# A change to a kernel

A Trainium2 kernel in raw Bass. Each change is traced through the code before it is run; then its result is given, and at the end why.

## The inputs

From the reference program:

~~~python
D_MODEL = 1024
BATCH = 1
SEQ = 2048
DEPTH = 1
DEC_BATCH = 1
DEC_SEQ = 64
PAST_LEN = 1024
CHUNK = 64
A_HEADS = 6
A_HEAD_DIM = 64
A_WIDTH = A_HEADS * A_HEAD_DIM
A_PAST_CHUNKS = 8
A_PAST_ROWS = A_PAST_CHUNKS * CHUNK
A_BAND = A_PAST_ROWS + CHUNK
A_REL_MIN = -(CHUNK - 1)
A_REL_MAX = 128
A_REL_SIZE = A_REL_MAX - A_REL_MIN + 1
ATT_SCALE = A_HEAD_DIM ** -0.5
B_HEADS = 6
B_HEAD_DIM = 64
B_WIDTH = B_HEADS * B_HEAD_DIM
B_GROUPS = 2
B_HPG = B_HEADS // B_GROUPS
B_STATE = 128
B_CONV = 4
B_CONV_DIM = B_WIDTH + 2 * B_GROUPS * B_STATE
SSD_CHUNK = 128
C_GROUPS = 4
C_GROUP_DIM = 64
C_WIDTH = C_GROUPS * C_GROUP_DIM
C_CHUNK = 128
D_MIX = A_WIDTH + B_WIDTH + C_WIDTH
IN_SIZES = (A_WIDTH, A_WIDTH, A_WIDTH, B_WIDTH, B_CONV_DIM, B_HEADS, C_WIDTH, C_WIDTH)
N_IN = 3 * A_WIDTH + B_WIDTH + B_CONV_DIM + B_HEADS + 2 * C_WIDTH
D_FF = 2816
FFN_CONV = 3
DN_ALPHA = (2 * DEPTH) ** 0.25
DN_BETA = (8 * DEPTH) ** -0.25
LN_EPS = 1e-5
RMS_EPS = 1e-5
~~~

The reference program's inputs, by name, type and shape:

~~~text
x_prompt: float32 [1, 2048, 1024]
x_sample: float32 [1, 64, 1024]
cache_attn_k: float32 [1, 1, 512, 6, 64]
cache_attn_v: float32 [1, 1, 512, 6, 64]
state_ssm: float32 [1, 1, 6, 64, 128]
state_ssm_conv: float32 [1, 1, 3, 896]
state_ffn_conv: float32 [1, 1, 2, 5632]
ln_in_g: float32 [1024]
ln_in_b: float32 [1024]
w_in: float32 [1, 1024, 2950]
attn_rel_bias: float32 [1, 6, 192]
ssm_conv_w: float32 [1, 4, 896]
ssm_conv_b: float32 [1, 896]
ssm_dt_bias: float32 [1, 6]
ssm_a_log: float32 [1, 6]
ssm_d: float32 [1, 6]
gmlp_w: float32 [1, 4, 128, 128]
gmlp_b: float32 [1, 4, 128]
mix_norm_g: float32 [1, 1024]
w_out: float32 [1, 1024, 1024]
ln1_g: float32 [1, 1024]
ln1_b: float32 [1, 1024]
ffn_w_in: float32 [1, 1024, 5632]
ffn_conv_w: float32 [1, 3, 5632]
ffn_conv_b: float32 [1, 5632]
ffn_w_out: float32 [1, 2816, 1024]
ln2_g: float32 [1, 1024]
ln2_b: float32 [1, 1024]
~~~

## The kernel

This version passes the check below. Parts that the changes do not touch are left out, as marked.

~~~python
import math
from contextlib import ExitStack
import concourse.bass as bass
from concourse import mybir
F32 = mybir.dt.float32
F32R = mybir.dt.float32r
ALU = mybir.AluOpType
ACT = mybir.ActivationFunctionType
P = 128
D = 1024
KD = D // P
SEQ = 2048
NSMP = 64
ROWS = SEQ + NSMP
NT = SEQ // P
CACHE = 512
HEADS = 6
HD = 64
AW = HEADS * HD
STATE = 128
XBC = AW + 4 * STATE
NXBC = XBC // P
CW = 256
CG = 4
DFF = 2816
# ... lines 26 to 32 left out
G0 = U0 + CW
N_IN = G0 + CW
PFW, PFN, READY = 2 * AW + XBC, 304, 3
HEAD_AT = 206304
# ... lines 37 to 42 stand in the diff
def alone(eng):
    eng.nop(nofuse=True)
def tile_rows(t):
    if isinstance(t, int):
        return slice(t * P, t * P + (NSMP if t == NT else P))
# ... lines 48 to 50 left out
class Place:
    def __init__(self, nc, ctx, stage):
        self.nc, self.ctx, self.stage = nc, ctx, stage
    def sb(self, name, shape, dt=F32):
        return self.ctx.enter_context(self.nc.sbuf_tensor(f"{self.stage}_{name}", shape, dt))
    def here(self):
        return -(-self.nc.sbuf_base // 32) * 32
    def over(self, name, at, shape, dt=F32):
        return self.nc.alloc_sbuf_tensor_at(f"{self.stage}_{name}", shape, dt, offset=at)
    def ps(self, name, shape):
        return self.ctx.enter_context(self.nc.psum_tensor(f"{self.stage}_{name}", shape, F32))
    def sem(self, name):
        return self.nc.alloc_semaphore(f"{self.stage}_{name}")
# ... lines 64 to 74 left out
def project_rows(nc, d):
    d["sbuf_base"] = nc.sbuf_base
    d["steps"] = {name: nc.alloc_sbuf_tensor(f"dt_{name}", [P, NT + 1, HEADS], F32)
                  for name in ("dt", "dta", "ncum", "ecum", "dts", "etot")}
    with nc.cleanup_on_exit(), ExitStack() as ctx:
        m = Place(nc, ctx, "pr")
        cols = [(V0, 512), (V0 + 512, 256), (G0, CW), (DT0, HEADS + CW)]
        at = [0, 512, 768, 1024]
        NW = 1024 + HEADS + CW
# ... lines 84 to 92 left out
        w_hi, w_lo = m.sb("w_hi", [P, KD, NW], F32R), m.sb("w_lo", [P, KD, NW], F32R)
# ... lines 94 to 99 left out
        ident = m.sb("ident", [P, P])
# ... lines 101 to 105 left out
        w_hi_done, w_lo_done = m.sem("w_hi_done"), m.sem("w_lo_done")
# ... lines 107 to 111 left out
        t_done, xt_done, hi_done, lo_done, y_done = m.sem("t_done"), m.sem("xt_done"), m.sem("hi_done"), m.sem("lo_done"), m.sem("y_done")
# ... lines 113 to 115 left out
        y_stored = [m.sem("y_stored0"), m.sem("y_stored1")]
# ... lines 117 to 122 left out
        def tiles(eng, step, then=None, before_last=None, behind_loop=None):
# ... lines 124 to 170 left out
                def load_x(t, p):
                    if isinstance(t, int) and t == NT:
                        pool.dma_start(x[:NSMP, p, :], d["x_sample"]).then_inc(x_loaded[p], 16)
                    else:
                        pool.dma_start(x[:, p, :], d["x_prompt"][tile_rows(t), :]).then_inc(x_loaded[p], 16)
                pool.wait_ge(w_hi_done, 1)
                load_x(1, 1)
                def step(t, p, i):
                    if not isinstance(t, int) or t + 2 <= NT:
                        pool.wait_ge(xg_done, t + 1)
                        alone(pool)
                        load_x(t + 2, p)
# ... lines 183 to 192 left out
                def load_next(k):
                    rows = slice(k * P, (k + 1) * P)
                    pool.dma_start(d["pf_w_raw"][:, k, 0:2 * AW], d["w_in"][rows, 0:2 * AW]).then_inc(next_loaded[k], 16)
                    pool.dma_start(d["pf_w_raw"][:, k, 2 * AW:], d["w_in"][rows, X0:X0 + XBC]).then_inc(next_loaded[k], 16)
# ... lines 197 to 360 left out
def project_features(nc, d):
    NC_, steps = NT + 1, d["steps"]
    with nc.cleanup_on_exit(), ExitStack() as ctx:
# ... lines 364 to 383 left out
        d.update(at_q=at_q, at_k=at_k, at_v=at_v)
# ... lines 385 to 393 left out
        NV = 8 * NXBC
        ident, vec_rows, vecs = m.sb("ident", [P, P]), m.sb("vec_rows", [NV, P]), m.sb("vecs", [P, 8, NXBC])
# ... lines 396 to 400 left out
        w_hi_done, w_lo_done = m.sem("w_hi_done"), m.sem("w_lo_done")
# ... lines 402 to 421 left out
        def groups(eng, step, then=None):
# ... lines 423 to 432 left out
        def rows_of(e, p, half=None):
# ... lines 434 to 497 left out
                def step(g, p, i):
                    if not isinstance(g, int) or g + 2 <= NG:
                        pool.wait_ge(xt_lo_done, g + 1)
                        alone(pool)
                        load_xt(g + 2, p)
# ... lines 503 to 546 left out
                def split_hi(g, p, i):
                    n = width(g)
                    act.wait_ge(xt_loaded[p], 16 * i + (16 if p else 0))
                    wait_if(act, y_done, NM * (g - 1))
                    for part in parts(p):
                        last = act.copy(part(0)[:, :, :n], part()[:, :, :n])
                    last.then_inc(xt_hi_done, 1)
# ... lines 554 to 609 left out
                def split_lo(g, p):
                    n = width(g)
                    dve.wait_ge(xt_hi_done, g + 1)
                    for part in parts(p):
                        last = dve.tensor_tensor(part(1)[:, :, :n], part()[:, :, :n], part(0)[:, :, :n].bitcast(F32), ALU.subtract)
                    last.then_inc(xt_lo_done, 1)
# ... lines 616 to 747 left out
    def block(self, k):
        return (k if k < CACHE // P else NT) if self.smp else self.first() + k
    def key_blocks(self, k, n):
        at = (k if k < CACHE // P else NT) if self.smp else self.first() + k
        return slice(at, at + n) if isinstance(at, int) else bass.ds(at, n)
def attention(nc, d):
    with nc.cleanup_on_exit(), ExitStack() as ctx:
# ... lines 755 to 762 left out
        ident, ident_r = m.sb("ident", [P, P]), m.sb("ident_r", [P, HD], F32R)
# ... lines 764 to 769 left out
        NFIRST, REST = 3, 512
# ... lines 771 to 776 left out
        s_done, biased, ntop_done, exp_done = m.sem("s_done"), m.sem("biased"), m.sem("ntop_done"), m.sem("exp_done")
# ... lines 778 to 780 left out
        o_stored = [m.sem("o_stored0"), m.sem("o_stored1")]
# ... lines 782 to 784 left out
        def tiles(eng, step, before_last=None):
# ... lines 786 to 797 left out
        def heads(eng, step, before_last=None):
# ... lines 799 to 837 left out
                def step(before, cur, after, p):
                    if after is not None and not (isinstance(after.t, int) and after.t == 1):
                        wait_if(sp, s_done, HEADS * cur.t)
                        alone(sp) if not isinstance(cur.t, int) else None
                        load(after, 1 - p)
# ... lines 843 to 865 left out
                def step(before, cur, after, p):
                    if before is not None:
                        store_o(before, 1 - p)
                    if isinstance(cur.t, int) and cur.t == LOOP0 - 1:
                        move_caches()
# ... lines 871 to 921 left out
                def step(prev, cur, nxt, nxt2):
                    if nxt2:
                        add_bias(nxt2)
                    take_rest(cur)
                    if prev:
                        normalise(prev)
# ... lines 928 to 958 left out
                def step(prev, cur, nxt, nxt2):
                    if nxt:
                        exp(nxt)
                    take_pt(cur)
# ... lines 963 to 1019 left out
                def step(prev, cur, nxt, nxt2):
                    if nxt2:
                        score(nxt2)
                    turn(cur)
                    if prev:
                        out(prev)
# ... lines 1026 to 1048 left out
def ssd_and_gmlp(nc, d):
    names = ("w_hi_done", "w_lo_done", "g_mix_loaded", "sq_done", "ms_done", "rms_done", "inv_done", "mx_done",
             "m_turned", "m_hi_done", "m_lo_done", "fin_stored")
    mo = {name: nc.alloc_semaphore(f"mo_{name}") for name in names}
    mo.update({name: [nc.alloc_semaphore(f"mo_{name}{i}") for i in range(n)] for name, n in (("w_loaded", KD), ("mx_loaded", 2), ("o_stored", 2))})
    d["mo"] = mo
    with nc.cleanup_on_exit(), ExitStack() as ctx:
        m = Place(nc, ctx, "sg")
        at = MO_AT
        for name, shape, dt in (("w_raw", [P, KD, D], F32), ("w_hi", [P, KD, D], F32R), ("w_lo", [P, KD, D], F32R), ("mt_hi", [P, 2, KD, P], F32R),
                                ("mt_lo", [P, 2, KD, P], F32R), ("mx", [P, 2, D], F32), ("g_mix", [P, D], F32), ("ss", [P, 8], F32),
                                ("rms", [P, 8], F32), ("inv", [P, 8], F32)):
            mo[name] = m.over(f"mo_{name}", at, shape, dt)
# ... lines 1062 to 1072 stand in the diff
        z, uv = m.sb("z", [P, 4, AW]), m.sb("uv", [P, 4, 2 * CW])
        dta_t, ncum_t = m.sb("dta_t", [P, 2, HEADS]), m.sb("ncum_t", [P, 2, HEADS])
        rows = m.sb("rows", [P, 2, AW + 2 * STATE])
# ... lines 1076 to 1082 stand in the diff
        small_loaded, wt_turned, wt_done = m.sem("small_loaded"), m.sem("wt_turned"), m.sem("wt_done")
# ... lines 1084 to 1090 left out
        o_stored, fin_stored = mo["o_stored"], mo["fin_stored"]
        fin_turned, fin_done, init_turned = m.sem("fin_turned"), m.sem("fin_done"), m.sem("init_turned")
        assert m.here() <= MO_AT
        def chunks(eng, step, also=None):
# ... lines 1095 to 1111 left out
        with nc.Block() as block:
# ... lines 1113 to 1136 left out
                def load_next(t):
                    if t == 4:
                        for k in range(KD):
                            sp.dma_start(mo["w_raw"][:, k, :], d["w_out"][k * P:(k + 1) * P, :]).then_inc(mo["w_loaded"][k], 16)
                        sp.dma_start(mo["g_mix"][:], bc_row(d["mix_norm_g"], D)).then_inc(mo["g_mix_loaded"], 16)
                    if t == 12:
                        for p in range(2):
                            sp.wait_ge(o_stored[p], 32)
                            sp.dma_start(mo["mx"][:, p, :], d["mixed"][tile_rows(p), :]).then_inc(mo["mx_loaded"][p], 16)
# ... lines 1146 to 1178 left out
                def step(t, b, p, i):
                    if not isinstance(t, int) or t + 1 <= NT:
                        scale(t + 1, 1 - p)
                    back(t, b, p, i)
# ... lines 1183 to 1199 left out
                def step(t, b, p, i):
                    if not isinstance(t, int) or t + 1 <= NT:
                        front(t + 1, 1 - p)
# ... lines 1203 to 1295 left out
                        dve.tensor_scalar(mo["ss"][:, 0:2], mo["ss"][:, 0:2], 1.0 / AW, EPS, ALU.mult, ALU.add)
                        dve.tensor_scalar(mo["ss"][:, 2:3], mo["ss"][:, 2:3], 1.0 / CW, EPS, ALU.mult, ALU.add).then_inc(mo["ms_done"], 1)
                        for k in range(MO_READY):
                            dve.wait_ge(mo["w_hi_done"], k + 1)
                            dve.tensor_tensor(mo["w_lo"][:, k, :], mo["w_raw"][:, k, :], mo["w_hi"][:, k, :].bitcast(F32),
                                              ALU.subtract).then_inc(mo["w_lo_done"], 1)
# ... lines 1302 to 1306 left out
                            last = dve.scalar_tensor_tensor(out=mo["mx"][:, 0, c:c + w], in0=mo["mx"][:, 0, c:c + w], scalar=mo["inv"][:, s:s + 1],
                                                            in1=mo["g_mix"][:, c:c + w], op0=ALU.mult, op1=ALU.mult)
# ... lines 1309 to 1314 left out
            def _(pe):
# ... lines 1316 to 1382 left out
                def turn_state(value):
                    pe.wait_ge(state_done, value)
                    for j in range(3):
                        last = pe.transpose(ps_st[:, j * P:(j + 1) * P], state[:, j * P:(j + 1) * P], ident[:])
                    last.then_inc(fin_turned, 1)
                chunks(pe, step)
# ... lines 1389 to 1405 stand in the diff
        w_hi_done, w_lo_done, mx_loaded = mo["w_hi_done"], mo["w_lo_done"], mo["mx_loaded"]
# ... lines 1407 to 1409 left out
        sum_done, bn_done, aggr_done, var_done, sd_done = (m.sem("sum_done"), m.sem("bn_done"), m.sem("aggr_done"), m.sem("var_done"),
# ... lines 1411 to 1426 stand in the diff
            return not isinstance(t, int) or t + ahead <= NT
        with nc.Block() as block:
            @block.sync
            def _(sp):
# ... lines 1431 to 1436 left out
                def load_x(t, p):
                    n = n_rows(t)
                    if not early(t):
                        sp.wait_ge(sum_done, t - 1)
                    alone(sp) if not early(t) else None
# ... lines 1442 to 1461 stand in the diff
                pool.dma_start(g_ln[:], bc_row(d["ln1_g"], D)).then_inc(vec_loaded, 16)
                pool.dma_start(b_ln[:], bc_row(d["ln1_b"], D)).then_inc(vec_loaded, 16)
                def store_yt(t, p):
                    n = n_rows(t)
                    pool.wait_ge(yt_done, t + 1)
                    alone(pool)
                    pool.dma_start(d["x1t"][:, :, tile_rows(t)], yt[:, p, :, :n]).then_inc(yt_stored[p], 16)
                def step(t, p, i):
                    n = n_rows(t)
                    if not (isinstance(t, int) and t == NT):
                        pool.wait_ge(y_done, t + 1)
                        alone(pool)
# ... lines 1474 to 1491 stand in the diff
                def hi_m(t, p):
# ... lines 1493 to 1504 left out
                def step(t, p, i):
# ... lines 1506 to 1510 left out
                    act.wait_ge(var_done, t + 1)
# ... lines 1512 to 1518 stand in the diff
                def scale(t, p):
                    n = n_rows(t)
                    dve.wait_ge(sq_done, t + 1)
                    dve.tensor_scalar(ss[:n, 0:2], ss[:n, 0:2], 1.0 / AW, EPS, ALU.mult, ALU.add)
# ... lines 1523 to 1543 left out
                def step(t, p, i):
# ... lines 1545 to 1570 left out
                    dve.scalar_tensor_tensor(out=y[:n, p, :], in0=y[:n, p, :], scalar=mv[:n, 0:1], in1=g_ln[:n, :],
                                             op0=ALU.subtract, op1=ALU.mult).then_inc(gain_done, 1)
# ... lines 1573 to 1579 stand in the diff
                def turn_m(t, p):
# ... lines 1581 to 1620 left out
def ffn_up(nc, d):
    fd = {name: nc.alloc_semaphore(f"fd_{name}") for name in ("w_hi_done", "w_lo_done", "h_hi_done", "h_lo_done", "states_stored")}
    fd.update({name: [nc.alloc_semaphore(f"fd_{name}{i}") for i in range(n)] for name, n in (("w_loaded", 4), ("h_loaded", 4), ("h_stored", 2))})
# ... lines 1624 to 1634 stand in the diff
        GAP = H + LASTP
        SMP = GAP + H
        ORDER = (1, 2, 6, 5, 7, 3, 4)
        SLOT = {p: i for i, p in enumerate(ORDER)}
        X_B11, X_B21, X_T2, X_T1, X_T3, X_B22, X_T4 = range(7)
        W_A11, W_A12, W_S2, W_S1, W_S3, W_S4, W_A22 = range(7)
# ... lines 1641 to 1682 stand in the diff
            for q in range(NQ):
                body(q, 0, 0)
                body(q, 1, 1)
                with eng.Fori(1, KF // 2 - 1) as i:
# ... lines 1687 to 1690 left out
        def is_first(q, j):
            return q == 0 and isinstance(j, int) and j == 0
# ... lines 1693 to 1700 left out
        def raws(q, j, p):
            return 16 * (KF * q + j - p) + (32 if p else 16)
# ... lines 1703 to 1710 left out
        with nc.Block() as block:
            @block.sync
            def _(sp):
                def load_half(j, p, half, done):
                    at = j * P + half * DFF
                    cols = slice(at, at + P) if isinstance(at, int) else bass.ds(at, P)
                    sp.dma_start(w_raw[:, p, half], d["ffn_w_in"][:, cols].rearrange("(k p) c -> p k c", p=P)).then_inc(done, 16)
# ... lines 1718 to 1720 left out
                def x_block(slot, ks, g, q, done):
# ... lines 1722 to 1725 left out
                    elif r == 0:
                        sp.dma_start(xb[:, slot, :, H:H + 352], d["x1t"][:, ks, 0:352]).then_inc(done, 16)
                    else:
                        sp.dma_start(xb[:, slot, :, 0:H + width(q)], d["x1t"][:, ks, r - H:r + width(q)]).then_inc(done, 16)
                def load_x(q):
# ... lines 1731 to 1748 stand in the diff
                    n = width(q)
                    r0 = PW * q
# ... lines 1751 to 1813 left out
            def differences(eng, q):
# ... lines 1815 to 1828 left out
                def t2_step():
                    eng.wait_ge(t_done, 4 * q + 2)
                    eng.tensor_tensor(t2, b22, t1, ALU.subtract).then_inc(t_done, 1)
                def t4_step():
                    eng.wait_ge(t_done, 4 * q + 3)
                    eng.tensor_tensor(t4, b21, t2, ALU.subtract).then_inc(t_done, 1)
# ... lines 1835 to 1841 stand in the diff
                pool.memset(xb[:, X_T1, :, SMP + NSMP:], 0.0)
                pool.memset(xb[:, X_B22, :, GAP:SMP], 0.0)
                pool.memset(xb[:, X_B22, :, SMP + NSMP:], 0.0).then_inc(xb_zeroed, 1)
            @block.scalar
# ... lines 1846 to 1855 stand in the diff
                        act.wait_ge(s_done, 4 * j + 2 + chunk)
                        if chunk == 1 and not (isinstance(j, int) and j < 2):
                            act.wait_ge(w_stored[p], stores(j, p))
# ... lines 1859 to 1864 stand in the diff
                    if slot < 2:
                        act.wait_ge(xb_loaded[slot], 16 * (q + 1))
                        act.wait_ge(xb_zeroed, 1)
# ... lines 1868 to 1885 left out
                def silu_c12(q, j):
                    u = KF * q + j
# ... lines 1888 to 1902 stand in the diff
                    u = KF * q + j
                    n = width(q)
                    w = H + n
# ... lines 1906 to 1979 left out
            def _(dve):
                def sums(j, p, steps):
                    a11, a12, a21, a22 = (w_raw[:, p, half, ks, :] for half in range(2) for ks in (slice(0, KH), slice(KH, KD)))
                    s1, s2, s3, s4 = (w_sum[:, p, s] for s in (W_S1, W_S2, W_S3, W_S4))
# ... lines 1984 to 1995 left out
                def split_lo(q, j, p, chunk):
# ... lines 1997 to 2001 left out
                    elif chunk < 3:
                        s = slice(W_S2, W_S1 + 1) if chunk == 1 else slice(W_S3, W_S4 + 1)
                        dve.tensor_tensor(w_lo[:, p, s], w_sum[:, p, s], w_hi[:, p, s].bitcast(F32),
                                          ALU.subtract).then_inc(w_lo_done, 1)
                    else:
                        dve.tensor_tensor(w_lo[:, p, W_A22], w_raw[:, p, 1, KH:], w_hi[:, p, W_A22].bitcast(F32),
                                          ALU.subtract).then_inc(w_lo_done, 1)
# ... lines 2009 to 2015 stand in the diff
                    n = width(q)
                    mt = j + KF * (order in (2, 4))
                    dve.wait_ge(tap0_done, 4 * u + order)
                    dve.scalar_tensor_tensor(out=out, in0=src[:, 1:1 + n], scalar=one(vecs[:, 1, :], mt), in1=out, op0=ALU.mult,
# ... lines 2020 to 2023 left out
                def products_h(q, j, p):
# ... lines 2025 to 2027 left out
# ... lines 2028 to 2048 stand in the diff
                    u = KF * q + j
                    dve.wait_ge(add_done, 3 * u + order)
                    dve.tensor_copy(dst[:, GAP:SMP], two(vecs[:, 4:6, :], mt)).then_inc(gap_done, 1)
# ... lines 2052 to 2120 left out
            def _(pe):
                def product(q, j, p, which, bank, first):
                    slot = SLOT[which]
                    n = H + width(q)
                    if q == 0 or CHUNK_OF[slot] in (0, 3):
                        pe.wait_ge(w_lo_done, splits(q, j, CHUNK_OF[slot]))
                    else:
                        pe.wait_ge(w_loaded[p][slot], 8 * (KF * (q - 1) + j - p) + 16)
                    if isinstance(j, int) and j == 0:
# ... lines 2130 to 2136 stand in the diff
                    last.then_inc(mm_done, 1)
# ... lines 2138 to 2164 left out
def ffn_down(nc, d):
    with nc.cleanup_on_exit(), ExitStack() as ctx:
# ... lines 2167 to 2173 left out
        w_hi, w_lo = fd["w"][:, :, 0], fd["w"][:, :, 1]
        y, g_ln, b_ln = raw[:, 0:2], raw[:, 2], raw[:, 3]
# ... lines 2176 to 2178 left out
        w_hi_done, w_lo_done = fd["w_hi_done"], fd["w_lo_done"]
# ... lines 2180 to 2184 left out
        y_stored = [m.sem("y_stored0"), m.sem("y_stored1")]
        def tiles(eng, step):
            step(2, 0, 1)
            step(3, 1, 1)
            with eng.Fori(2, NT // 2) as i:
                step(2 * i, 0, i)
                step(2 * i + 1, 1, i)
            step(NT, 0, NT // 2)
# ... lines 2193 to 2223 left out
                def load_x(t, p):
                    sp.dma_start(y[:n_rows(t), p, :], d["x1_rows"][tile_rows(t), :]).then_inc(x_loaded[p], 16)
# ... lines 2226 to 2239 left out
                def step(t, p, i):
                    for c in range(NPC):
                        load_piece(t, c)
                        if c == 8:
                            sp.wait_ge(y_stored[p], 16 * i)
                            alone(sp)
                            load_x(t, p)
# ... lines 2247 to 2258 left out
                def step(t, p, i):
                    store(t - 1, 1 - p)
# ... lines 2261 to 2278 left out
                def step(t, p, i):
                    for c in range(NPC):
                        hi(Piece(t, c))
                        if c == 1 and is_tile(t, 2):
                            root(0)
                        if c == 4:
                            root(t - 1)
# ... lines 2286 to 2362 left out
                def step(t, p, i):
                    if not (isinstance(t, int) and t < 4):
                        pe.wait_ge(sum_done, t - 1)
                    for c in range(NPC):
                        multiply(Piece(t, c), p)
# ... lines 2368 to 2378 left out
OUTPUTS = [
# ... lines 2380 to 2387 left out
SCRATCH = [
# ... lines 2389 to 2410 left out
~~~

## The check

Each version is built for the chip and then run in the instruction-level simulator with its race detector on. The run must end, and the outputs must be finite and agree with the reference within bounds. A version can fail by a data race, a semaphore race, a deadlock, NaN or inf, wrong values, a read of memory that it has not written, or a refusal by the build. The simulator fills memory that was never written with NaN and refuses most reads of bytes that still belong to an earlier tile.

## Change 1, to the kernel above

~~~diff
--- before.py
+++ after.py
@@ -37,6 +37,8 @@
 MO_AT = 102272
 MIX_PARTS = [(0, AW), (AW, AW), (2 * AW, CW)]
 MO_READY = 1
+MO_LOW = 64736
+FU_H, FU_ROWS, FU_WX = 2, 352, 356
 def wait_if(eng, sem, value):
     if not isinstance(value, int) or value > 0:
         eng.wait_ge(sem, value)
@@ -1062,11 +1064,12 @@
             at += 4 * math.prod(shape[1:])
         mo_sq = m.over("mo_sq", MO_AT + 4 * D * (3 * KD - 1), [P, D])
         NC_ = NT + 1
+        st_out, ob, oc = m.sb("st_out", [P, 2, 3, P]), m.sb("ob", [P, 2, AW]), m.sb("oc", [P, 2, CW])
         ident, upper, ones = m.sb("ident", [P, P]), m.sb("upper", [P, P]), m.sb("ones", [P, P])
         dt, dta, ncum, ecum, dts, etot = (d["steps"][name] for name in ("dt", "dta", "ncum", "ecum", "dts", "etot"))
         d_row = m.sb("d_row", [P, HEADS])
         ws, wt, gb = m.sb("ws", [P, CG, P]), m.sb("wt", [P, CG, P]), m.sb("gb", [P, CG])
-        st_in, st_out = m.sb("st_in", [P, 3, P]), m.sb("st_out", [P, 2, 3, P])
+        st_in = m.sb("st_in", [P, 3, P])
         state = m.sb("state", [P, AW])
         decayed = m.sb("decayed", [P, AW])
         xbc = m.sb("xbc", [P, 4, NXBC, P])
@@ -1076,7 +1079,6 @@
         xdt, xds, xd = m.sb("xdt", [P, 2, AW]), m.sb("xds", [P, 2, AW]), m.sb("xd", [P, 2, AW])
         seg, cbm, mix = m.sb("seg", [P, 2, HEADS, P]), m.sb("cbm", [P, 2, 2, P]), m.sb("mix", [P, 2, HEADS, P])
         y1, y2, y3 = m.sb("y1", [P, AW]), m.sb("y2", [P, AW]), m.sb("y3", [P, AW])
-        ob, oc = m.sb("ob", [P, 2, AW]), m.sb("oc", [P, 2, CW])
         ps_a, ps_r = m.ps("ps_a", [P, 1024]), m.ps("ps_r", [P, 1024])
         ps_c, ps_off, ps_diag, ps_st = m.ps("ps_c", [P, 512]), m.ps("ps_off", [P, 512]), m.ps("ps_diag", [P, 512]), m.ps("ps_st", [P, 512])
         zero_done, ident_done, const_done = m.sem("zero_done"), m.sem("ident_done"), m.sem("const_done")
@@ -1389,17 +1391,32 @@
                 turn_state(NT + 3)
     nc.sbuf_base = d["sbuf_base"]
 def mix_out(nc, d):
+    names = ("xb_zeroed", "rest_loaded", "t_done", "x_hi_done", "x_lo_done", "s_done", "w_hi_done", "w_lo_done", "smp_stored")
+    fu = {name: nc.alloc_semaphore(f"fu_{name}") for name in names}
+    fu.update({name: [nc.alloc_semaphore(f"fu_{name}{i}") for i in range(2)] for name in ("xb_loaded", "y_stored", "yt_stored")})
+    d["fu"] = fu
     with nc.cleanup_on_exit(), ExitStack() as ctx:
         m = Place(nc, ctx, "mo")
+        fu_at, KH = m.here(), KD // 2
+        xb, x_hi = m.over("fu_xb", fu_at, [P, 7, KH, FU_WX]), m.over("fu_x_hi", fu_at + 28 * KH * FU_WX, [P, 7, KH, FU_WX], F32R)
+        x_lo0 = m.over("fu_x_lo0", MO_AT, [P, KH, FU_WX], F32R)
+        w_at = MO_AT + 4 * KH * FU_WX
+        fu_w, fu_sum = m.over("fu_w", w_at, [P, 2, 7, 2, KH, P], F32R), m.over("fu_sum", w_at, [P, 2, 7, 2, KH, P])
+        fu.update(at=fu_at, xb=xb, x_hi=x_hi, x_lo0=x_lo0, w=fu_w, w_sum=fu_sum)
+        unit_raw = m.over("unit_raw", fu_at + 28 * KH * FU_WX, [P, 2, KD, P])
+        below = m.sb("below", [P, (MO_LOW - fu_at) // 4])
         segs = MIX_PARTS
         mo = d["mo"]
         w_raw, w_hi, w_lo, mt_hi, mt_lo, mx, g_mix = (mo[name] for name in ("w_raw", "w_hi", "w_lo", "mt_hi", "mt_lo", "mx", "g_mix"))
         ss, rms, inv = (mo[name][:, 0:3] for name in ("ss", "rms", "inv"))
-        g_ln, b_ln = m.sb("g_ln", [P, D]), m.sb("b_ln", [P, D])
-        x, y, sq = m.sb("x", [P, 2, D]), m.sb("y", [P, 2, D]), m.sb("sq", [P, D])
-        yt = m.sb("yt", [P, 2, KD, P])
+        x, g_ln, sq0 = m.sb("x", [P, 2, D]), m.sb("g_ln", [P, D]), m.sb("sq0", [P, AW])
         stats, mv, sd, rs = m.sb("stats", [P, 2, 6]), m.sb("mv", [P, 2]), m.sb("sd", [P, 2]), m.sb("rs", [P, 1])
         ident = m.sb("ident", [P, P])
+        late = m.here()
+        y, yt = m.sb("y", [P, 2, D]), m.sb("yt", [P, 2, KD, P])
+        assert late >= fu_at + 28 * KH * FU_WX + 16 * KH * FU_WX and m.here() <= fu_at + 56 * KH * FU_WX
+        b_ln, sq1 = m.sb("b_ln", [P, D]), m.sb("sq1", [P, AW + CW])
+        squares_of = [sq0[:], sq1[:, 0:AW], sq1[:, AW:]]
         assert m.here() <= MO_AT
         ps_m, ps_y, ps_t = m.ps("ps_m", [P, KD, P]), m.ps("ps_y", [P, 2, D]), m.ps("ps_t", [P, KD, P])
         zero_done, ident_done = m.sem("zero_done"), m.sem("ident_done")
@@ -1411,16 +1428,25 @@
                                                            m.sem("sd_done"))
         rs_done, gain_done, y_done = m.sem("rs_done"), m.sem("gain_done"), m.sem("y_done")
         y_turned, yt_done = m.sem("y_turned"), m.sem("yt_done")
-        smp_stored = m.sem("smp_stored")
-        y_stored, yt_stored = [m.sem("y_stored0"), m.sem("y_stored1")], [m.sem("yt_stored0"), m.sem("yt_stored1")]
-        def tiles(eng, step):
+        unit_loaded = m.sem("unit_loaded")
+        smp_stored, y_stored, yt_stored = fu["smp_stored"], fu["y_stored"], fu["yt_stored"]
+        def tiles(eng, step, also=None):
             step(0, 0, 0)
             step(1, 1, 0)
-            with eng.Fori(1, 7) as i:
+            with eng.Fori(1, 4) as i:
                 step(2 * i, 0, i)
                 step(2 * i + 1, 1, i)
-            for t in (14, 15, 16):
+            for t in range(8, NT + 1):
+                if also and t < 14:
+                    also(t)
                 step(t, t % 2, t // 2)
+        X_B11, X_B21, X_T2, X_T1, X_T3, X_B22, X_T4 = range(7)
+        W_A11, W_A12, W_S2, W_S1, W_S3, W_S4 = range(6)
+        first_rows = FU_H + FU_ROWS
+        def landed(eng):
+            eng.wait_ge(mo["o_stored"][0], 32 * 9)
+            eng.wait_ge(mo["o_stored"][1], 32 * 8)
+            eng.wait_ge(mo["fin_stored"], 32)
         def early(t):
             return isinstance(t, int) and t < 2
         def exists(t, ahead):
@@ -1442,20 +1468,32 @@
                     sp.dma_start(x[:n, p, :], d["x_rows"][tile_rows(t), :]).then_inc(x_loaded[p], 16)
                 load_x(0, 0)
                 load_x(1, 1)
-                sp.wait_ge(mo["o_stored"][0], 32 * 9)
-                sp.wait_ge(mo["o_stored"][1], 32 * 8)
+                landed(sp)
                 def step(t, p, i):
                     if exists(t, 2):
                         load_mx(t + 2, p)
                     if exists(t, 2):
                         load_x(t + 2, p)
-                tiles(sp, step)
+                def load_next(t):
+                    if t != 8:
+                        return
+                    sp.wait_ge(w_lo_done, KD)
+                    for half in range(2):
+                        cols = slice(half * DFF, half * DFF + P)
+                        sp.dma_start(unit_raw[:, half], d["ffn_w_in"][:, cols].rearrange("(k p) c -> p k c", p=P)).then_inc(unit_loaded, 16)
+                    for p in range(2):
+                        sp.wait_ge(yt_stored[p], 16 * 3)
+                    low, high, r = slice(0, KH), slice(KH, KD), FU_ROWS
+                    sp.dma_start(xb[:, X_B11, :, FU_H:first_rows], d["x1t"][:, low, 0:r]).then_inc(fu["xb_loaded"][0], 16)
+                    sp.dma_start(xb[:, X_B21, :, FU_H:first_rows], d["x1t"][:, high, 0:r]).then_inc(fu["xb_loaded"][1], 16)
+                    sp.dma_start(xb[:, X_T1, :, 0:first_rows], d["x1t"][:, low, r - FU_H:2 * r]).then_inc(fu["rest_loaded"], 16)
+                    sp.dma_start(xb[:, X_B22, :, 0:first_rows], d["x1t"][:, high, r - FU_H:2 * r]).then_inc(fu["rest_loaded"], 16)
+                tiles(sp, step, load_next)
                 rows = slice(SEQ, ROWS)
                 sp.wait_ge(y_done, NT + 1)
                 sp.dma_start(d["x1_rows"][rows, :], y[:NSMP, 0, :]).then_inc(smp_stored, 16)
                 sp.wait_ge(yt_done, NT + 1)
                 sp.dma_start(d["x1t"][:, :, rows], yt[:, 0, :, :NSMP]).then_inc(smp_stored, 16)
-                sp.wait_ge(smp_stored, 32)
             @block.gpsimd
             def _(pool):
                 make_identity(pool, ident, zero_done, ident_done)
@@ -1474,18 +1512,18 @@
                         pool.dma_start(d["x1_rows"][tile_rows(t), :], y[:n, p, :]).then_inc(y_stored[p], 16)
                     if not (isinstance(t, int) and t == 0):
                         store_yt(t - 1, 1 - p)
-                tiles(pool, step)
-                pool.wait_ge(mo["fin_stored"], 32)
-                for p in range(2):
-                    pool.wait_ge(y_stored[p], 16 * 8)
-                    pool.wait_ge(yt_stored[p], 16 * 8)
+                def zero_halo(t):
+                    if t == 8:
+                        landed(pool)
+                        pool.memset(xb[:, X_B11:X_B21 + 1, :, 0:FU_H], 0.0).then_inc(fu["xb_zeroed"], 1)
+                tiles(pool, step, zero_halo)
             @block.scalar
             def _(act):
                 def squares(t, p, i):
                     n = n_rows(t)
                     act.wait_ge(mx_loaded[p], 16 * (i + 1))
                     for s, (c, w) in enumerate(segs):
-                        last = act.activation(sq[:n, c:c + w], mx[:n, p, c:c + w], ACT.Square, accum_out=ss[:n, s:s + 1])
+                        last = act.activation(squares_of[s][:n], mx[:n, p, c:c + w], ACT.Square, accum_out=ss[:n, s:s + 1])
                     last.then_inc(sq_done, 1)
                     act.wait_ge(ms_done, t + 1)
                     act.activation(rms[:n, :], ss[:n, :], ACT.Sqrt).then_inc(rms_done, 1)
@@ -1512,7 +1550,22 @@
                     act.activation(sd[:n, 1:2], sd[:n, 0:1], ACT.Sqrt).then_inc(sd_done, 1)
                     if not (isinstance(t, int) and t == 0):
                         take_yt(t - 1, 1 - p, i - 1 + p)
-                tiles(act, step)
+                def split_next(t):
+                    if t == 9:
+                        act.wait_ge(unit_loaded, 32)
+                        act.wait_ge(w_lo_done, KD)
+                        act.copy(fu_w[:, 0, W_A11:W_A12 + 1, 0], unit_raw[:, 0].rearrange("p (a k) c -> p a k c", a=2)).then_inc(fu["w_hi_done"], 1)
+                    if t == 10:
+                        act.wait_ge(fu["s_done"], 4)
+                        for s in (slice(W_S2, W_S1 + 1), slice(W_S3, W_S4 + 1)):
+                            act.copy(fu_w[:, 0, s, 0], fu_sum[:, 0, s, 1]).then_inc(fu["w_hi_done"], 1)
+                    if t == 12:
+                        act.wait_ge(fu["w_lo_done"], 1)
+                        act.wait_ge(fu["s_done"], 4)
+                        act.wait_ge(fu["xb_loaded"][0], 16)
+                        act.wait_ge(fu["xb_zeroed"], 1)
+                        act.copy(x_hi[:, X_B11, :, :first_rows], xb[:, X_B11, :, :first_rows]).then_inc(fu["x_hi_done"], 1)
+                tiles(act, step, split_next)
                 take_yt(NT, 0, NT // 2)
             @block.vector
             def _(dve):
@@ -1573,7 +1626,45 @@
                     dve.wait_ge(gain_done, t + 1)
                     dve.scalar_tensor_tensor(out=y[:n, p, :], in0=y[:n, p, :], scalar=rs[:n, :], in1=b_ln[:n, :],
                                              op0=ALU.mult, op1=ALU.add).then_inc(y_done, 1)
-                tiles(dve, step)
+                def sum_next(t):
+                    def block(slot):
+                        return xb[:, slot, :, :first_rows]
+                    a11, a12, a21, a22 = (unit_raw[:, half, ks, :] for half in range(2) for ks in (slice(0, KH), slice(KH, KD)))
+                    s1, s2, s3, s4 = (fu_sum[:, 0, s, 1] for s in (W_S1, W_S2, W_S3, W_S4))
+                    if t == 9:
+                        dve.wait_ge(unit_loaded, 32)
+                        dve.tensor_tensor(s1, a21, a22, ALU.add).then_inc(fu["s_done"], 1)
+                        dve.wait_ge(fu["s_done"], 1)
+                        dve.tensor_tensor(s2, s1, a11, ALU.subtract).then_inc(fu["s_done"], 1)
+                        dve.wait_ge(fu["s_done"], 2)
+                        dve.tensor_tensor(s4, a12, s2, ALU.subtract).then_inc(fu["s_done"], 1)
+                        dve.tensor_tensor(s3, a11, a21, ALU.subtract).then_inc(fu["s_done"], 1)
+                    if t == 10:
+                        dve.wait_ge(fu["w_hi_done"], 1)
+                        dve.tensor_tensor(fu_w[:, 0, W_A11:W_A12 + 1, 1], unit_raw[:, 0].rearrange("p (a k) c -> p a k c", a=2),
+                                          fu_w[:, 0, W_A11:W_A12 + 1, 0].bitcast(F32), ALU.subtract).then_inc(fu["w_lo_done"], 1)
+                        for done in fu["xb_loaded"]:
+                            dve.wait_ge(done, 16)
+                        dve.wait_ge(fu["rest_loaded"], 32)
+                        dve.wait_ge(fu["xb_zeroed"], 1)
+                        dve.tensor_tensor(block(X_T3), block(X_B22), block(X_T1), ALU.subtract).then_inc(fu["t_done"], 1)
+                    if t == 11:
+                        for i, s in enumerate((slice(W_S2, W_S1 + 1), slice(W_S3, W_S4 + 1))):
+                            dve.wait_ge(fu["w_hi_done"], i + 2)
+                            dve.tensor_tensor(fu_w[:, 0, s, 1], fu_sum[:, 0, s, 1], fu_w[:, 0, s, 0].bitcast(F32),
+                                              ALU.subtract).then_inc(fu["w_lo_done"], 1)
+                    if t == 12:
+                        dve.wait_ge(fu["t_done"], 1)
+                        dve.tensor_tensor(block(X_T1), block(X_T1), block(X_B11), ALU.subtract).then_inc(fu["t_done"], 1)
+                        dve.wait_ge(fu["t_done"], 2)
+                        dve.tensor_tensor(block(X_T2), block(X_B22), block(X_T1), ALU.subtract).then_inc(fu["t_done"], 1)
+                    if t == 13:
+                        dve.wait_ge(fu["t_done"], 3)
+                        dve.tensor_tensor(block(X_T4), block(X_B21), block(X_T2), ALU.subtract).then_inc(fu["t_done"], 1)
+                        dve.wait_ge(fu["x_hi_done"], 1)
+                        dve.tensor_tensor(x_lo0[:, :, :first_rows], block(X_B11), x_hi[:, X_B11, :, :first_rows].bitcast(F32),
+                                          ALU.subtract).then_inc(fu["x_lo_done"], 1)
+                tiles(dve, step, sum_next)
             @block.tensor
             def _(pe):
                 pe.wait_ge(ident_done, 1)
@@ -1624,11 +1715,11 @@
     d["fd"] = fd
     with nc.cleanup_on_exit(), ExitStack() as ctx:
         m = Place(nc, ctx, "fu")
-        H = 2
+        H = FU_H
         NQ = 3
-        PW = 704
+        PW = 2 * FU_ROWS
         KH = KD // 2
-        WX = 356
+        WX = FU_WX
         MT = 2 * KF
         NU = NQ * KF
         LASTP = SEQ - 2 * PW - 354
@@ -1641,42 +1732,51 @@
         CHUNK_OF = (0, 0, 1, 1, 2, 2, 3)
         CHUNKS = [slice(W_A11, W_A12 + 1), slice(W_S2, W_S1 + 1), slice(W_S3, W_S4 + 1), slice(W_A22, W_A22 + 1)]
         head_at = m.here()
-        xb = m.sb("xb", [P, 7, KH, WX])
+        fu = d["fu"]
+        assert head_at == fu["at"]
+        xb, xb_place = fu["xb"], m.sb("xb_place", [P, 7, KH, WX])
         fd_raw, fd_h_raw = m.over("fd_raw", head_at, [P, 4, D]), m.over("fd_h_raw", head_at + 16 * D, [P, 4, 2, P])
         fd_h_hi, fd_h_lo = (m.over(name, head_at + 20 * D + 4 * D * i, [P, 4, 2, P], F32R) for i, name in enumerate(("fd_h_hi", "fd_h_lo")))
         fd_w = m.over("fd_w", head_at + 28 * D, [P, KF, 2, D], F32R)
         fd.update(raw=fd_raw, h_raw=fd_h_raw, h_hi=fd_h_hi, h_lo=fd_h_lo, w=fd_w)
-        x_hi, x_lo = m.sb("x_hi", [P, 7, KH, WX], F32R), m.sb("x_lo", [P, 7, KH, WX], F32R)
+        x_hi, x_hi_place = fu["x_hi"], m.sb("x_hi_place", [P, 7, KH, WX])
+        part = m.sb("part", [P, 3, WX])
+        vecs, ident = m.sb("vecs", [P, 6, MT]), m.sb("ident", [P, P])
+        between = m.sb("between", [P, (MO_AT - m.here()) // 4])
+        x_lo0, x_lo0_place = fu["x_lo0"], m.sb("x_lo0_place", [P, KH, WX])
+        w, w_place = fu["w"], m.sb("w_place", [P, 2, 7, 2, KH, P])
+        w_hi, w_lo = w[:, :, :, 0], w[:, :, :, 1]
+        w_sum = fu["w_sum"][:, :, :, 1]
+        x_lo_rest = m.sb("x_lo_rest", [P, 6, KH, WX], F32R)
         w_raw = m.sb("w_raw", [P, 2, 2, KD, P])
-        w_at = m.here()
-        w = m.sb("w", [P, 2, 7, 2, KH, P], F32R)
-        w_hi, w_lo = w[:, :, :, 0], w[:, :, :, 1]
-        w_sum = m.over("w_sum", w_at, [P, 2, 7, 2, KH, P])[:, :, :, 1]
         w_split = nc.dram_tensor("fu_w_split", (KF, 4, P, 2 * KH * P), F32, kind="Internal").ap()
-        part = m.sb("part", [P, 3, WX])
         c = m.sb("c", [P, 3, WX])
         gate0, gate1, val0, val1 = (m.sb("gate0", [P, 2, 354]), m.sb("gate1", [P, 354]), m.sb("val0", [P, 354]), m.sb("val1", [P, 354]))
-        vecs, states = m.sb("vecs", [P, 6, MT]), m.sb("states", [P, 4, MT])
-        ident = m.sb("ident", [P, P])
+        states = m.sb("states", [P, 4, MT])
         vec_rows, states_t = c[0:2 * MT, :, 0:P], part[0:2 * MT, 0:2, 0:P]
         p1, u2, p5 = part[:, 0], part[:, 1], part[:, 2]
         c11, c12, c22 = c[:, 0], c[:, 1], c[:, 2]
         ps_a, ps_b, ps_c, ps_v = m.ps("ps_a", [P, 2, 512]), m.ps("ps_b", [P, 2, 512]), m.ps("ps_c", [P, 2, 512]), m.ps("ps_v", [P, 512])
         zero_done, ident_done = m.sem("zero_done"), m.sem("ident_done")
         vec_loaded, vec_turned, vec_done = m.sem("vec_loaded"), m.sem("vec_turned"), m.sem("vec_done")
-        xb_zeroed, rest_loaded = m.sem("xb_zeroed"), m.sem("rest_loaded")
-        xb_loaded = [m.sem("xb_loaded0"), m.sem("xb_loaded1")]
-        t_done, x_hi_done, x_lo_done = m.sem("t_done"), m.sem("x_hi_done"), m.sem("x_lo_done")
-        first_raw_loaded, raw_loaded = m.sem("first_raw_loaded"), [m.sem("raw_loaded0"), m.sem("raw_loaded1")]
+        xb_zeroed, rest_loaded, xb_loaded, t_done, x_hi_done, x_lo_done, s_done, w_hi_done, w_lo_done = (fu[name] for name in (
+            "xb_zeroed", "rest_loaded", "xb_loaded", "t_done", "x_hi_done", "x_lo_done", "s_done", "w_hi_done", "w_lo_done"))
+        raw_loaded = [m.sem("raw_loaded0"), m.sem("raw_loaded1")]
         w_stored = [m.sem("w_stored0"), m.sem("w_stored1")]
         w_loaded = [{i: m.sem(f"w_loaded{p}_{i}") for i in range(W_S2, W_S4 + 1)} for p in range(2)]
-        s_done, w_hi_done, w_lo_done = m.sem("s_done"), m.sem("w_hi_done"), m.sem("w_lo_done")
         mm_done, copy_done, add_done, gap_done = m.sem("mm_done"), m.sem("copy_done"), m.sem("add_done"), m.sem("gap_done")
         tap0_done, tap1_done, conv_done, gate_done, h_done = (m.sem("tap0_done"), m.sem("tap1_done"), m.sem("conv_done"),
                                                               m.sem("gate_done"), m.sem("h_done"))
         state_done = m.sem("state_done")
         h_stored, states_stored = fd["h_stored"], fd["states_stored"]
         states_turned, states_done = m.sem("states_turned"), m.sem("states_done")
+        def stores_landed(eng):
+            for p in range(2):
+                eng.wait_ge(fu["y_stored"][p], 16 * 8)
+                eng.wait_ge(fu["yt_stored"][p], 16 * 8)
+            eng.wait_ge(fu["smp_stored"], 32)
+        def x_low(slot):
+            return x_lo_rest[:, slot - 1] if slot else x_lo0[:]
         def width(q):
             return 354 if q == NQ - 1 else 352
         def units(eng, body):
@@ -1731,18 +1831,16 @@
                     lo_k, hi_k = slice(0, KH), slice(KH, KD)
                     x_block(X_B11, lo_k, 0, q, xb_loaded[0])
                     x_block(X_B21, hi_k, 0, q, xb_loaded[1])
-                    if q == 0:
-                        load_half(0, 0, 1, raw_loaded[0])
                     x_block(X_T1, lo_k, 1, q, rest_loaded)
                     x_block(X_B22, hi_k, 1, q, rest_loaded)
-                load_half(0, 0, 0, first_raw_loaded)
-                load_x(0)
+                load_half(0, 0, 1, raw_loaded[0])
                 taps = d["ffn_conv_w"].rearrange("c (m p) -> (c m) p", p=P)
                 sp.dma_start(vec_rows[:, 0, :], taps[0:2 * MT, :]).then_inc(vec_loaded, 16)
                 sp.dma_start(vec_rows[0:MT, 1, :], taps[2 * MT:3 * MT, :]).then_inc(vec_loaded, 16)
                 sp.dma_start(vec_rows[MT:2 * MT, 1, :], d["ffn_conv_b"].rearrange("(m p) -> m p", p=P)).then_inc(vec_loaded, 16)
                 sp.dma_start(vec_rows[:, 2, :], d["state_ffn_conv"].rearrange("c (m p) -> (c m) p", p=P)).then_inc(vec_loaded, 16)
                 load_raw(0, 1, 1)
+                stores_landed(sp)
                 def store_h(q, j):
                     u = KF * q + j
                     k = slice(j, j + 1) if isinstance(j, int) else bass.ds(j, 1)
@@ -1835,7 +1933,6 @@
                 return t3_step, t1_step, t2_step, t4_step
             @block.gpsimd
             def _(pool):
-                pool.memset(xb[:, X_B11:X_B21 + 1, :, 0:H], 0.0).then_inc(xb_zeroed, 1)
                 make_identity(pool, ident, zero_done, ident_done)
                 pool.wait_ge(x_lo_done, 7 * (NQ - 1))
                 pool.memset(xb[:, X_T1, :, GAP:SMP], 0.0)
@@ -1846,10 +1943,7 @@
             def _(act):
                 def split_hi(q, j, p, chunk):
                     if chunk == 0:
-                        if is_first(q, j):
-                            act.wait_ge(first_raw_loaded, 16)
-                        else:
-                            act.wait_ge(raw_loaded[p], raws(q, j, p))
+                        act.wait_ge(raw_loaded[p], raws(q, j, p))
                         wait_if(act, mm_done, 7 * (KF * q + j - 1))
                         act.copy(w_hi[:, p, W_A11:W_A12 + 1], w_raw[:, p, 0].rearrange("p (a k) c -> p a k c", a=2)).then_inc(w_hi_done, 1)
                     elif chunk < 3:
@@ -1859,6 +1953,8 @@
                         s = slice(W_S2, W_S1 + 1) if chunk == 1 else slice(W_S3, W_S4 + 1)
                         act.copy(w_hi[:, p, s], w_sum[:, p, s]).then_inc(w_hi_done, 1)
                     else:
+                        if is_first(q, j):
+                            act.wait_ge(raw_loaded[p], raws(q, j, p))
                         act.copy(w_hi[:, p, W_A22], w_raw[:, p, 1, KH:]).then_inc(w_hi_done, 1)
                 def split_x_hi(q, slot):
                     n = H + width(q)
@@ -1888,15 +1984,10 @@
                     n = width(q)
                     act.wait_ge(conv_done, 4 * u + 3)
                     act.activation(gate1[:, :n], gate1[:, :n], ACT.Silu).then_inc(gate_done, 1)
-                split_hi(0, 0, 0, 0)
-                for slot in range(2):
+                for slot in range(1, 6):
+                    if slot == X_T3:
+                        stores_landed(act)
                     split_x_hi(0, slot)
-                split_hi(0, 0, 0, 1)
-                split_x_hi(0, 2)
-                split_x_hi(0, 3)
-                split_hi(0, 0, 0, 2)
-                split_x_hi(0, 4)
-                split_x_hi(0, 5)
                 split_hi(0, 0, 0, 3)
                 split_x_hi(0, 6)
                 def body(q, j, p):
@@ -2009,7 +2100,7 @@
                 def split_x_lo(q, slot):
                     n = H + width(q)
                     dve.wait_ge(x_hi_done, 7 * q + slot + 1)
-                    dve.tensor_tensor(x_lo[:, slot, :, :n], xb[:, slot, :, :n], x_hi[:, slot, :, :n].bitcast(F32),
+                    dve.tensor_tensor(x_low(slot)[:, :, :n], xb[:, slot, :, :n], x_hi[:, slot, :, :n].bitcast(F32),
                                       ALU.subtract).then_inc(x_lo_done, 1)
                 def taps(q, j, order, out, src):
                     u = KF * q + j
@@ -2028,21 +2119,8 @@
                     dve.tensor_tensor(val1[:, :n], val1[:, :n], gate1[:, :n], ALU.mult).then_inc(h_done, 1)
                     dve.wait_ge(conv_done, 4 * u + 4)
                     dve.tensor_tensor(val0[:, :n], val0[:, :n], gate0[:, p, :n], ALU.mult).then_inc(h_done, 1)
-                steps = differences(dve, 0)
-                split_lo(0, 0, 0, 0)
-                split_x_lo(0, 0)
-                split_x_lo(0, 1)
-                sums(0, 0, (0,))
-                for step in steps[0:3]:
-                    step()
-                split_lo(0, 0, 0, 1)
-                sums(0, 0, (1,))
-                split_x_lo(0, 2)
-                steps[3]()
-                split_x_lo(0, 3)
-                split_lo(0, 0, 0, 2)
-                split_x_lo(0, 4)
-                split_x_lo(0, 5)
+                for slot in range(1, 6):
+                    split_x_lo(0, slot)
                 split_lo(0, 0, 0, 3)
                 split_x_lo(0, 6)
                 def sample_state(q, j, order, dst, mt):
@@ -2130,7 +2208,7 @@
                         pe.wait_ge(x_lo_done, 7 * q + slot + 1)
                     out = bank[:, p, :n]
                     for k in range(KH):
-                        wh, wl, xh, xl = w_hi[:, p, slot, k, :], w_lo[:, p, slot, k, :], x_hi[:, slot, k, :n], x_lo[:, slot, k, :n]
+                        wh, wl, xh, xl = w_hi[:, p, slot, k, :], w_lo[:, p, slot, k, :], x_hi[:, slot, k, :n], x_low(slot)[:, k, :n]
                         pe.matmul(out, wh, xh, start=first and k == 0, stop=False, skip_group_check=True)
                         pe.matmul(out, wh, xl, start=False, stop=False, skip_group_check=True)
                         last = pe.matmul(out, wl, xh, start=False, stop=k == KH - 1, skip_group_check=True)
~~~

### Trace

1. Hunks in order.
 - Constants MO_LOW=64736, FU_H=2, FU_ROWS=352, FU_WX=356.
 - `ssd_and_gmlp`: `st_out`, `ob`, `oc` are allocated first.
 - `mix_out` set-up: `fu` semaphores and overlays `xb`, `x_hi`, `x_lo0`, `fu_w`/`fu_sum`, `unit_raw`; `below` reserves low space; `sq` becomes `sq0`/`sq1`.
 - `tiles`: Fori(1,4), then t=8..16 unrolled with an `also` hook; `landed` added.
 - SP: `load_next` added, end wait on `smp_stored` removed.
 - Pool: `zero_halo` added, end waits removed.
 - ACT: `split_next`. DVE: `sum_next`.
 - `ffn_up`: new layout, `fu` semaphores reused, `stores_landed`, first-unit loads, sums and splits removed, `x_low(slot)`.

2. Layout of `mix_out`. One `xb` slot is 4*356*4 = 5696 bytes, so seven take 39872. From 64736: `x` to 72928, `g_ln` to 77024, `sq0` to 78560, four small tensors at 32-byte padding to 78720, `ident` to 79232 = `late`. `y` and `yt` end at 95616. `b_ln` (4096) and `sq1` (2560) end at 102272, exactly MO_AT, so `assert m.here() <= MO_AT` holds. The other assert needs fu_at <= 16576 and fu_at >= 15872. The base is not printed; 16384, the 16 KiB scratch, fits. With it `xb` is 16384..56256, `x_hi` 56256..96128, and `unit_raw` 56256..64448, below `x`.

3. Layout of `ffn_up`. After `x_hi` at 96128: `part` to 100416, `vecs` to 101472, `ident` to 101984; `between` takes 288 and ends at 102272. `x_lo0_place` ends at 107968, where `w_at` = MO_AT + 5696 also stands. `w_place` ends at 165312, `x_lo_rest` 199488, `w_raw` 215872, `c` 220160, `gate0` 223008, three vectors 227328, `states` 228032. That is under 229376. `assert head_at == fu["at"]` compares two `here()` values taken inside the same kind of cleanup scope.

4. Do early `fu_w` writes hit live projection weights? `mo["w_raw"]` is 102272..135040 and `w_hi` starts at 135040. Slots 0..5 of p=0 end at 107968+24576 = 132544. Slot 6 would cross into `w_hi`, but `mix_out` writes only up to W_S4=5. `x_lo0` is inside old `w_raw` too. Readers of `w_raw` are finished: SP waits `w_lo_done, KD` before `unit_raw` is loaded, ACT waits it directly, and DVE waits `unit_loaded, 32`. The increments of the later seven weight blocks are left out; one per block, as in the printed MO_READY loop, gives 8 = KD.

5. `unit_raw` shares bytes with `x_hi` slot 0. Could ACT at t=12 overwrite it too soon? S sums read both halves and reach `s_done` 4; the low split reads half 0 and reaches `w_lo_done` 1, itself behind ACT's copy via `w_hi_done` 1. ACT waits `fu["w_lo_done"], 1` and `fu["s_done"], 4` first, which orders all readers.

6. `xb` over bytes of the previous stage. `st_out`, `ob`, `oc` now lie low, inside `below`, and their stores may still run. SP's loads and Pool's memset both follow `landed`, with 32*9, 32*8 and `fin_stored` 32. DVE writes X_T3 only after `rest_loaded`. `x` and `g_ln` start at 64736, above those three buffers.

7. DRAM `x1t`. Blocks read columns 0:352 and 350:704, the latter 354 wide as the destination. Tiles 0..5 cover 768 columns, three per parity, so 16*3 is right. The Trainium skill's DMA page warns that two DMAs sharing one semaphore can fill a count early. Could tile 6 fill tile 4's 48? Its store needs `yt_done`, and `take_yt` must rewrite the same `yt` slot after tile 4's store; its waits are left out. The argument passed, `i - 1 + p`, counts earlier stores of the slot.

8. Progress. SP at t=8 has issued loads through tile 9, and tile 5's yt store needs only Pool step 6. DVE at t=9 makes S sums before its own step 9. ACT at t=10 needs `s_done` 4 from there. DVE at t=10 needs `w_hi_done` 1 from ACT's t=9; at t=11 it needs 2 and 3 from ACT's t=10. ACT at t=12 needs DVE's t=10, and DVE at t=13 needs ACT's t=12. No wait points to a later hook of its own partner, so no cycle. Fori gives t=2..7, then 8..16: 17 tiles.

9. Arithmetic. S1=A21+A22, S2=S1-A11, S4=A12-S2, S3=A11-A21; dependent reads wait 1 and 2. T3=B22-T1 before T1 becomes T1-B11, then T2=B22-T1, T4=B21-T2, each behind `t_done` 1, 2, 3; T2 and T4 match the printed `t2_step`, `t4_step`. The raw S value and low part share bytes: DVE overwrites after `w_hi_done, i + 2`.

10. Counts entering `ffn_up`. `w_hi_done` and `w_lo_done` are 3, and chunk 3 makes 4. `x_hi_done` and `x_lo_done` are 1; slots 1..6 make 7. `s_done` 4, `t_done` 4, `xb_loaded` 16, `rest_loaded` 32 equal the removed sequence. `raw_loaded[0]` gets 16 from half 1, which raws(0,0,0)=16 asks; unit 2 asks 48 = 16+32. Half 0 is no longer loaded, and chunk 3 reads only half 1.

11. Removed end waits: `smp_stored`, `y_stored`, `yt_stored`, `fin_stored`. Stores may still read 79232..95616. `x_hi` slots 1..3 end at 79040; ACT calls `stores_landed` before slot 4. `part` starts at 96128, and the early `w_raw` and `c` loads are far above. Stores per parity are 8, and `smp_stored` gets 32. SP also waits before any later block of `x1t`. `fin_stored` moved into `landed`.

12. Could moving `part` harm the next stage? `states_t` lives in `part`. `fd_w` starts at head+28672 with 8192 per k, so `part` now lies under k=6 instead of k=20. If its state store is still in flight, `ffn_down` must wait `states_stored` before k=6. Those lines are left out, as is the number of blocks prefetched; four blocks of `fd_w` would end at head+61440, inside `x_hi`. Nothing printed shows a failure.

13. Operands: ACT and DVE work on SBUF with matching shapes [P,2,4,128] and [P,4,354]; Pool memsets SBUF. `squares_of` widths 384, 384, 256 match MIX_PARTS. `x_low(0)` gives `x_lo0`, written at t=13 before PE's `x_lo_done` wait. New names are unique in the printed code.

14. Weighing: no printed line yields a fault. The riskiest new access is ACT's write of `x_hi` slot 0 over `unit_raw`, closed by `act.wait_ge(fu["w_lo_done"], 1)` with `s_done` 4. The remaining doubt is the unseen ordering around `part` in `ffn_down`. The forecast is a pass.

Verdict before the run: it passes the check (chance of passing: 77 in 100).

### Result

The version passed the check. It also gave the right result on a Trainium2 chip.

## Why change 1 passed

A near version failed with a data race:

~~~text
RaceCondition: Single-core race (core 0)
WRITE(mo_fu_x_hi_10342) without proper synchronization with prior op READ(mo_y) that updates fu_smp_stored to 16, but this WRITE only waited on fu_smp_stored >= 0 since its last clear or decrement (385 increments before that are not counted). The prior op is SDMA packets on HWDGE queue of SP (qSPDynamicHW) engines 0,1,2,3,4,5,6,7,8,9,10,11,12,13,14,15 (#521 on engine 0).
[cut]
~~~

From that version to this one (the hunks that bear on the fault; 7 others are left out):

~~~diff
--- before.py
+++ after.py
@@ -1410,9 +1410,12 @@
         w_raw, w_hi, w_lo, mt_hi, mt_lo, mx, g_mix = (mo[name] for name in ("w_raw", "w_hi", "w_lo", "mt_hi", "mt_lo", "mx", "g_mix"))
         ss, rms, inv = (mo[name][:, 0:3] for name in ("ss", "rms", "inv"))
-        g_ln, b_ln = m.sb("g_ln", [P, D]), m.sb("b_ln", [P, D])
-        x, y, sq = m.sb("x", [P, 2, D]), m.sb("y", [P, 2, D]), m.sb("sq", [P, D])
-        yt = m.sb("yt", [P, 2, KD, P])
+        x, g_ln, sq0 = m.sb("x", [P, 2, D]), m.sb("g_ln", [P, D]), m.sb("sq0", [P, AW])
         stats, mv, sd, rs = m.sb("stats", [P, 2, 6]), m.sb("mv", [P, 2]), m.sb("sd", [P, 2]), m.sb("rs", [P, 1])
         ident = m.sb("ident", [P, P])
+        late = m.here()
+        y, yt = m.sb("y", [P, 2, D]), m.sb("yt", [P, 2, KD, P])
+        assert late >= fu_at + 28 * KH * FU_WX + 16 * KH * FU_WX and m.here() <= fu_at + 56 * KH * FU_WX
+        b_ln, sq1 = m.sb("b_ln", [P, D]), m.sb("sq1", [P, AW + CW])
+        squares_of = [sq0[:], sq1[:, 0:AW], sq1[:, AW:]]
         assert m.here() <= MO_AT
         ps_m, ps_y, ps_t = m.ps("ps_m", [P, KD, P]), m.ps("ps_y", [P, 2, D]), m.ps("ps_t", [P, KD, P])
@@ -1763,4 +1771,9 @@
         h_stored, states_stored = fd["h_stored"], fd["states_stored"]
         states_turned, states_done = m.sem("states_turned"), m.sem("states_done")
+        def stores_landed(eng):
+            for p in range(2):
+                eng.wait_ge(fu["y_stored"][p], 16 * 8)
+                eng.wait_ge(fu["yt_stored"][p], 16 * 8)
+            eng.wait_ge(fu["smp_stored"], 32)
         def x_low(slot):
             return x_lo_rest[:, slot - 1] if slot else x_lo0[:]
@@ -1828,8 +1841,5 @@
                 sp.dma_start(vec_rows[:, 2, :], d["state_ffn_conv"].rearrange("c (m p) -> (c m) p", p=P)).then_inc(vec_loaded, 16)
                 load_raw(0, 1, 1)
-                for p in range(2):
-                    sp.wait_ge(fu["y_stored"][p], 16 * 8)
-                    sp.wait_ge(fu["yt_stored"][p], 16 * 8)
-                sp.wait_ge(fu["smp_stored"], 32)
+                stores_landed(sp)
                 def store_h(q, j):
                     u = KF * q + j
@@ -1976,4 +1986,6 @@
                     act.activation(gate1[:, :n], gate1[:, :n], ACT.Silu).then_inc(gate_done, 1)
                 for slot in range(1, 6):
+                    if slot == X_T3:
+                        stores_landed(act)
                     split_x_hi(0, slot)
                 split_hi(0, 0, 0, 3)
~~~

The easiest place to break is the end of `mix_out`. It no longer waits for its last stores, while `ffn_up` lays `x_hi` over their sources. With a base of 16384 (the base is not printed, but the asserts allow it), `x_hi` spans 56256 to 96128, and `y` and `yt` span 79232 to 95616. Slots 1 to 3 end at 79040. Slot 4, `X_T3`, is the first to reach `y`, and ACT calls `stores_landed(act)` just before it. That covers `smp_stored` 32 and 16*8 on each `y_stored` and `yt_stored`.

In the near version only SP made these waits. ACT's loop went straight through `split_x_hi(0, slot)`. `y` then lay at 81120 to 89312, so slot 4 (79040 to 84736) is likely the write named. The message shows the writer had waited only on `fu_smp_stored >= 0`, so it was not ordered after SP's store that read `mo_y`.

The rule comes from the message: the overwriting instruction must itself be ordered after the DMA read. The Trainium skill's DMA page agrees that only the full increment shows a DMA is done. The new order of `y` and `yt` also ends both below `part` at 96128. In the near version `yt` reached 101600, over `part`.

The trace in hindsight. The forecast was right. Step 11 decided it: stores still reading 79232..95616, slots 1..3 ending at 79040, and `stores_landed` ahead of slot 4. That is the hazard of the near version's message, although step 14 ranked `x_hi` slot 0 over `unit_raw` as riskier. The base of 16384 in step 2 was assumed; the asserts only allow it. Steps 4 (later `w_lo_done` increments), 7 (`take_yt` waits) and 12 (`part` under `fd_w` k=6 in `ffn_down`) rested partly on left-out lines. The pass settles for the simulator that no race or deadlock arises there. The right result on the chip shows no harm in that run, but it does not prove an order.

To carry over. When end-of-stage waits for DMA stores are removed so that the next stage can start early, compute the byte range of each store's source and find the first write of each engine into it. For a compute engine's write over the source of an SP store, as here, order that write after the full store count, either by its own engine's wait or through a semaphore raised by an instruction that waited for it. A wait on the DMA-issuing engine alone does not cover it.
